# The ScalarE root step of the feature-major normalisations: a reciprocal square root activation instead of Sqrt

A Trainium2 kernel in raw Bass, reviewed for correctness before it was run.

## The reference

~~~python
import math
import jax, jax.numpy as jnp
from jax import lax
import numpy as np
D_MODEL = 1024
BATCH = 1
SEQ = 256
DEPTH = 2
N_MIXERS = 2
CONV_WIDTH = 31
SSM_GROUP = 16
SSM_GROUPS = D_MODEL // SSM_GROUP
SSM_STATE = 64
DT_MIN = 1e-3
DT_MAX = 1e-1
D_FF_DENSE = 2816
N_EXPERTS = 8
TOP_K = 2
D_FF_EXPERT = 3584
NORM_EPS = 1e-6
N_CONV_LAYERS = (DEPTH + 1) // 2
N_SSM_LAYERS = DEPTH // 2
kernel_name = "hybrid_conformer_s5_moe_adaln"
F32 = jnp.float32
def rms_norm(x, g):
    x32 = x.astype(F32)
    y = x32 * lax.rsqrt(jnp.mean(x32 * x32, axis=-1, keepdims=True) + NORM_EPS)
    return (y * g.astype(F32)).astype(x.dtype)
def layer_norm(x, g, b):
    x32 = x.astype(F32)
    mu = jnp.mean(x32, axis=-1, keepdims=True)
    xc = x32 - mu
    var = jnp.mean(xc * xc, axis=-1, keepdims=True)
    return (xc * lax.rsqrt(var + NORM_EPS) * g.astype(F32) + b.astype(F32)).astype(x.dtype)
def conformer_conv(h, w_pw1, b_pw1, w_dw, b_dw, ln_g, ln_b, w_pw2, b_pw2):
    u = h @ w_pw1 + b_pw1
    a, g = jnp.split(u, 2, axis=-1)
    u = a * jax.nn.sigmoid(g)
    u = lax.conv_general_dilated(
        u, w_dw[:, None, :].astype(u.dtype),
        window_strides=(1,), padding=[(CONV_WIDTH - 1, 0)],
        dimension_numbers=("NWC", "WIO", "NWC"),
        feature_group_count=D_MODEL) + b_dw
    u = jax.nn.silu(layer_norm(u, ln_g, ln_b))
    return u @ w_pw2 + b_pw2
def _ssm_combine(left, right):
    ar_i, ai_i, br_i, bi_i = left
    ar_j, ai_j, br_j, bi_j = right
    ar = ar_j * ar_i - ai_j * ai_i
    ai = ar_j * ai_i + ai_j * ar_i
    br = ar_j * br_i - ai_j * bi_i + br_j
    bi = ar_j * bi_i + ai_j * br_i + bi_j
    return (ar, ai, br, bi)
def s5_layer(h, a_re, a_im, log_dt, b_re, b_im, c_re, c_im, d_skip, w_glu, b_glu):
    nb, ns, _ = h.shape
    h32 = h.astype(F32)
    u = h32.reshape(nb, ns, SSM_GROUPS, SSM_GROUP)
    dt = jnp.exp(log_dt.astype(F32))[:, None]
    lam_re = a_re.astype(F32)
    lam_im = a_im.astype(F32)
    mag = jnp.exp(dt * lam_re)
    ab_re = mag * jnp.cos(dt * lam_im)
    ab_im = mag * jnp.sin(dt * lam_im)
    den = lam_re * lam_re + lam_im * lam_im
    f_re = ((ab_re - 1.0) * lam_re + ab_im * lam_im) / den
    f_im = (ab_im * lam_re - (ab_re - 1.0) * lam_im) / den
    br = b_re.astype(F32)
    bim = b_im.astype(F32)
    bb_re = f_re[..., None] * br - f_im[..., None] * bim
    bb_im = f_re[..., None] * bim + f_im[..., None] * br
    bu_re = jnp.einsum("bsgc,gpc->bsgp", u, bb_re)
    bu_im = jnp.einsum("bsgc,gpc->bsgp", u, bb_im)
    a_seq_re = jnp.broadcast_to(ab_re[None, None], (1, ns, SSM_GROUPS, SSM_STATE))
    a_seq_im = jnp.broadcast_to(ab_im[None, None], (1, ns, SSM_GROUPS, SSM_STATE))
    _, _, st_re, st_im = lax.associative_scan(
        _ssm_combine, (a_seq_re, a_seq_im, bu_re, bu_im), axis=1)
    y = (jnp.einsum("bsgp,gcp->bsgc", st_re, c_re.astype(F32))
         - jnp.einsum("bsgp,gcp->bsgc", st_im, c_im.astype(F32)))
    y = y.reshape(nb, ns, D_MODEL) + d_skip.astype(F32) * h32
    y = jax.nn.gelu(y)
    z = y @ w_glu.astype(F32) + b_glu.astype(F32)
    za, zg = jnp.split(z, 2, axis=-1)
    return (za * jax.nn.sigmoid(zg)).astype(h.dtype)
def swiglu(t, w_gate, w_up, w_down):
    return (jax.nn.silu(t @ w_gate) * (t @ w_up)) @ w_down
def moe_swiglu(h, w_router, b_router, w_gate, w_up, w_down):
    nb, ns, d = h.shape
    t = h.reshape(nb * ns, d)
    logits = (t @ w_router + b_router).astype(F32)
    top_vals, top_idx = lax.top_k(logits, TOP_K)
    top_w = jax.nn.softmax(top_vals, axis=-1)
    gates = jnp.sum(jax.nn.one_hot(top_idx, N_EXPERTS, dtype=F32) * top_w[..., None], axis=1)
    out = jnp.zeros((nb * ns, d), F32)
    for e in range(N_EXPERTS):
        out = out + gates[:, e:e + 1] * swiglu(t, w_gate[e], w_up[e], w_down[e]).astype(F32)
    return out.reshape(nb, ns, d).astype(h.dtype)
def setup_inputs(seed: int = 0) -> dict:
    key = jax.random.key(seed)
    ks = iter(jax.random.split(key, 40))
    D, G, P = D_MODEL, SSM_GROUPS, SSM_STATE
    def nrm(shape, scale):
        return jax.random.normal(next(ks), shape, F32) * scale
    def gain(shape):
        return 1.0 + nrm(shape, 0.01)
    nA, nB = N_CONV_LAYERS, N_SSM_LAYERS
    inp = {}
    inp["x"] = nrm((BATCH, SEQ, D), 1.0)
    inp["c"] = nrm((BATCH, D), 1.0)
    inp["mod_w"] = nrm((DEPTH, D, 6 * D), D ** -0.5)
    inp["mod_b"] = nrm((DEPTH, 6 * D), 0.01)
    inp["norm1_g"] = gain((DEPTH, D))
    inp["norm2_g"] = gain((DEPTH, D))
    inp["conv_w_pw1"] = nrm((nA, D, 2 * D), D ** -0.5)
    inp["conv_b_pw1"] = nrm((nA, 2 * D), 0.01)
    inp["conv_w_dw"] = nrm((nA, CONV_WIDTH, D), CONV_WIDTH ** -0.5)
    inp["conv_b_dw"] = nrm((nA, D), 0.01)
    inp["conv_ln_g"] = gain((nA, D))
    inp["conv_ln_b"] = nrm((nA, D), 0.01)
    inp["conv_w_pw2"] = nrm((nA, D, D), D ** -0.5)
    inp["conv_b_pw2"] = nrm((nA, D), 0.01)
    inp["ssm_a_re"] = -0.5 * jnp.exp(nrm((nB, G, P), 0.01))
    inp["ssm_a_im"] = math.pi * jnp.arange(P, dtype=F32)[None, None, :] + nrm((nB, G, P), 0.01)
    inp["ssm_log_dt"] = jax.random.uniform(next(ks), (nB, G), F32,
                                           math.log(DT_MIN), math.log(DT_MAX))
    inp["ssm_b_re"] = nrm((nB, G, P, SSM_GROUP), (2 * SSM_GROUP) ** -0.5)
    inp["ssm_b_im"] = nrm((nB, G, P, SSM_GROUP), (2 * SSM_GROUP) ** -0.5)
    inp["ssm_c_re"] = nrm((nB, G, SSM_GROUP, P), (2 * P) ** -0.5)
    inp["ssm_c_im"] = nrm((nB, G, SSM_GROUP, P), (2 * P) ** -0.5)
    inp["ssm_d"] = nrm((nB, D), 1.0)
    inp["ssm_w_glu"] = nrm((nB, D, 2 * D), D ** -0.5)
    inp["ssm_b_glu"] = nrm((nB, 2 * D), 0.01)
    inp["ffn_w_gate"] = nrm((nA, D, D_FF_DENSE), D ** -0.5)
    inp["ffn_w_up"] = nrm((nA, D, D_FF_DENSE), D ** -0.5)
    inp["ffn_w_down"] = nrm((nA, D_FF_DENSE, D), D_FF_DENSE ** -0.5)
    inp["moe_w_router"] = nrm((nB, D, N_EXPERTS), D ** -0.5)
    inp["moe_b_router"] = nrm((nB, N_EXPERTS), 0.01)
    inp["moe_w_gate"] = nrm((nB, N_EXPERTS, D, D_FF_EXPERT), D ** -0.5)
    inp["moe_w_up"] = nrm((nB, N_EXPERTS, D, D_FF_EXPERT), D ** -0.5)
    inp["moe_w_down"] = nrm((nB, N_EXPERTS, D_FF_EXPERT, D), D_FF_EXPERT ** -0.5)
    inp["final_norm_g"] = gain((D,))
    return inp
def reference(x, c, mod_w, mod_b, norm1_g, norm2_g,
              conv_w_pw1, conv_b_pw1, conv_w_dw, conv_b_dw, conv_ln_g, conv_ln_b,
              conv_w_pw2, conv_b_pw2,
              ssm_a_re, ssm_a_im, ssm_log_dt, ssm_b_re, ssm_b_im, ssm_c_re, ssm_c_im,
              ssm_d, ssm_w_glu, ssm_b_glu,
              ffn_w_gate, ffn_w_up, ffn_w_down,
              moe_w_router, moe_b_router, moe_w_gate, moe_w_up, moe_w_down,
              final_norm_g):
    cond = jax.nn.silu(c.astype(F32))
    h = x
    for i in range(DEPTH):
        j = i // N_MIXERS
        mod = cond @ mod_w[i].astype(F32) + mod_b[i].astype(F32)
        sh1, sc1, g1, sh2, sc2, g2 = jnp.split(mod[:, None, :], 6, axis=-1)
        y = (rms_norm(h, norm1_g[i]).astype(F32) * (1.0 + sc1) + sh1).astype(h.dtype)
        if i % N_MIXERS == 0:
            y = conformer_conv(y, conv_w_pw1[j], conv_b_pw1[j], conv_w_dw[j], conv_b_dw[j],
                               conv_ln_g[j], conv_ln_b[j], conv_w_pw2[j], conv_b_pw2[j])
        else:
            y = s5_layer(y, ssm_a_re[j], ssm_a_im[j], ssm_log_dt[j], ssm_b_re[j], ssm_b_im[j],
                         ssm_c_re[j], ssm_c_im[j], ssm_d[j], ssm_w_glu[j], ssm_b_glu[j])
        h = (h.astype(F32) + g1 * y.astype(F32)).astype(x.dtype)
        y = (rms_norm(h, norm2_g[i]).astype(F32) * (1.0 + sc2) + sh2).astype(h.dtype)
        if i % 2 == 0:
            y = swiglu(y, ffn_w_gate[j], ffn_w_up[j], ffn_w_down[j])
        else:
            y = moe_swiglu(y, moe_w_router[j], moe_b_router[j],
                           moe_w_gate[j], moe_w_up[j], moe_w_down[j])
        h = (h.astype(F32) + g2 * y.astype(F32)).astype(x.dtype)
    return rms_norm(h, final_norm_g)
_drawn_inputs = setup_inputs
def setup_inputs(seed=0):
    import zlib
    import numpy as np
    out = dict(_drawn_inputs(seed))
    spreads = {}
    factors = {'norm1_g': 10.049,
     'conv_b_pw1': 8.0,
     'conv_b_dw': 3.472,
     'conv_ln_g': 36.034,
     'conv_ln_b': 36.252,
     'conv_b_pw2': 26.352,
     'ssm_a_re': 64.0,
     'ssm_log_dt': 26.312,
     'ssm_b_im': 25.16,
     'ssm_c_re': 27.16,
     'ssm_b_glu': 29.186,
     'moe_b_router': 25.198,
     'final_norm_g': 30.593,
     'norm2_g': 7.226,
     'ssm_a_im': 8.0,
     'ssm_b_re': 8.0,
     'ssm_c_im': 8.0}
    for name, (base, spread) in spreads.items():
        noise = np.random.default_rng([zlib.crc32(name.encode()), seed]).standard_normal(out[name].shape)
        drawn = base * np.exp(spread * noise) if base else spread * noise
        out[name] = __import__('jax').numpy.asarray(drawn.astype(out[name].dtype))
    for name, factor in factors.items():
        out[name] = (out[name] * factor).astype(out[name].dtype)
    return out
~~~

## The kernel before

This version passed the check below.

Parts that the change does not touch are left out, as marked.

~~~python
from contextlib import ExitStack
import numpy as np
import concourse.bass as bass
from concourse import mybir
F32 = mybir.dt.float32
F32R = mybir.dt.float32r
I32 = mybir.dt.int32
ACT = mybir.ActivationFunctionType
ALU = mybir.AluOpType
AX = mybir.AxisListType
P = 128
D, T, DEPTH = 1024, 256, 2
KC = D // P
TB = T // P
TAPS = 31
PE_TAPS, POOL_TAPS = 2, 8
S5_TURNS = {2: (0, 1), 4: (2, 3, 4), 6: (5, 6, 7)}
S5_LAST = (8, 9, 10, 11)
TAP_RING = 4
GROUPS, GC, NS = 64, 16, 64
TILES = GROUPS * NS // P
H = T // 2
NG = 8
FD, FE, NE = 2816, 3584, 8
FBLOCKS = FD // 256
EPS = 1e-6
EARLY_SLOTS = 4
SH1, SC1, G1, SH2, SC2, G2 = range(6)
MOD_ORDER = [(0, SC1), (0, SH1), (0, SC2), (0, SH2), (0, G1), (0, G2),
             (1, SC1), (1, SH1), (1, G1), (1, SC2), (1, SH2), (1, G2)]
CONV_MODS, NORM_MODS, FFN_MODS, S5_MODS = 2, 4, 6, 8
FFN_MOD_BLOCKS = (2, 4, 6, 8)
# ... lines 33 to 52 left out
STREAM = early_stream()
SHIFT = -len(STREAM) % EARLY_SLOTS
WHERE = {(k, i): n for n, (k, i) in enumerate(STREAM)}
DMAS_OF = {"mod": 1, "pw1": 2, "pw2": 1, "gu": 2, "down": 1, "glu": 2}
# ... lines 57 to 74 left out
UNITS = split_units()
UNIT = {x: n for n, x in enumerate(UNITS)}
# ... lines 77 to 80 left out
FT = FE // 512
# ... lines 82 to 88 left out
HALVES = expert_halves()
NH = len(HALVES)
AT = {x: n for n, x in enumerate(HALVES)}
RAW_SLOTS = 14
HI_SLOTS, LO_SLOTS = 3, 2
assert NH % RAW_SLOTS == 0 and NH % HI_SLOTS == 0 and NH % LO_SLOTS == 0
HW = 2048
T_AFTER = {AT[("U", j + 1, 1)]: j for j in range(FT - 1)}
T_AFTER[AT[("D", FT - 3, 1)]] = FT - 1
NCOMB = 2 * TB
COMB_AFTER = {AT[("U", m, 1)]: m for m in range(NCOMB)}
COMB_SLOTS = list(COMB_AFTER)
SEL_T_AFTER = AT[("U", 4, 1)]
GATHER_AFTER = {AT[("D", FT - 3, 1)]: 0, AT[("D", FT - 2, 1)]: 1}
MAX_WIDE = 3
MAX_ITEMS = NE + 1
MAX_ROWS = NE + MAX_WIDE + 1
MAGIC = 1.5 * 2.0 ** 23
LOG2E = 1.4426950408889634
LN2_HI, LN2_LO = 0.693359375, -2.12194440e-4
TWO_PI = [6.28125, 0.0019350051879882812, 3.0199159819567e-7]
EXP_COEF = [1.0 / 5040, 1.0 / 720, 1.0 / 120, 1.0 / 24, 1.0 / 6, 0.5, 1.0]
ROWS = {}
# ... lines 112 to 122 left out
ROW_TILES = [96, 128, TAPS * KC - 128, 112, 96]
def trunk(nc, x, c, mod_w, mod_b, norm1_g, norm2_g, w_pw1, b_pw1, w_dw, b_dw, ln_g, ln_b, w_pw2,
# ... lines 125 to 127 left out
    with ctx:
        BASE = 16512
        def at(name, shape, offset, dtype=F32):
            return nc.alloc_sbuf_tensor_at(name, shape, dtype, offset=BASE + offset)
        def sem(name):
            return ctx.enter_context(nc.semaphore(name))
        KB = 1024
# ... lines 135 to 137 left out
        LOW = 80 * KB
# ... lines 139 to 151 left out
        B = 112 * KB
        x_tok = at("x_tok", [P, TB, D], B)
        PAD = T + TAPS - 1
# ... lines 155 to 189 left out
        M = 192 * KB
# ... lines 191 to 203 left out
        iota_t = at("iota_t", [P, H], M + 6976)
        nrm = at("nrm", [P, 3, T], M + 8000)
        modacc_s5 = at("modacc_s5", [P, 512], M + 8000)
        sel = at("sel", [P, TB, P], M + 8000)
# ... lines 208 to 217 left out
        R = M + 15168
# ... lines 219 to 236 left out
        psum = [ctx.enter_context(nc.psum_tensor(f"bank{n}", [P, 512], F32)) for n in range(8)]
# ... lines 238 to 274 left out
        ab_ready = sem("ab_ready")
        sq_ready, sum_ready, var_ready, std_ready = (sem(n) for n in ("sq_ready", "sum_ready", "var_ready", "std_ready"))
        raw_ready, y_ready = sem("raw_ready"), sem("y_ready")
        pair_done, sig_ready, pair_used = sem("pair_done"), sem("sig_ready"), sem("pair_used")
# ... lines 279 to 319 left out
        TABLES_AT = [0, 4, 4] + [3] * 8
# ... lines 321 to 329 left out
        CONSUMED = {"mod_part": mod_part, "pair_done": pair_done,
# ... lines 331 to 333 left out
        DVE_FROM = PE_TAPS + POOL_TAPS
# ... lines 335 to 352 left out
        ROW_NAMES = sorted(ROWS, key=lambda name: name != "c")
# ... lines 354 to 382 left out
                                     src.rearrange("(k p) n -> p k n", p=P)).then_inc(a, 16)
                elif kind == "gu":
                    for g, w in enumerate((w_gate, w_up)):
                        src = w[0, :, i * 256:(i + 1) * 256]
                        sp.dma_start(early(n, KC)[:, :, g * 256:(g + 1) * 256],
                                     src.rearrange("(k p) n -> p k n", p=P)).then_inc(a, 16)
                elif kind == "pw2":
                    src = w_pw2[0, :, i * 512:(i + 1) * 512]
                    sp.dma_start(early(n, KC), src.rearrange("(k p) n -> p k n", p=P)).then_inc(a, 16)
                else:
                    src = w_down[0, i * 256:(i + 1) * 256, :]
                    sp.dma_start(early(n, 4)[:, 0:2, :], src.rearrange("(k p) n -> p k n", p=P)).then_inc(a, 16)
            def half(e, n):
                kind, j, h = HALVES[n]
                s = n % RAW_SLOTS
                e1 = bass.ds(e, 1)
                if kind == "D":
                    src = e_down[0, e1, j * 512 + h * 256:j * 512 + (h + 1) * 256, :]
                    src = src.rearrange("e (k p) n -> p (e k) n", p=P)
                    dst = ring[:, s * HW:(s + 1) * HW].rearrange("p (k n) -> p k n", k=2)
                else:
                    w = e_gate if kind == "G" else e_up
                    src = w[0, e1, h * 512:(h + 1) * 512, j * 512:(j + 1) * 512]
                    src = src.rearrange("e (k p) n -> p (e k) n", p=P)
                    dst = ring[:, s * HW:(s + 1) * HW].rearrange("p (k n) -> p k n", k=4)
                sp.dma_start(dst, src).then_inc(raw_in[s], 16)
            for n in range(NH):
                if n < 2 * EARLY_SLOTS:
                    if n % 2 == 0:
                        m = len(STREAM) - EARLY_SLOTS + n // 2
                        name, count = consumed(m)
                        sp.wait_ge(CONSUMED[name], count)
                elif n >= RAW_SLOTS:
                    sp.wait_ge(lo_ready, n - RAW_SLOTS + 1)
                half(0, n)
            sp.wait_ge(items_ready, 1)
            total = sp.value_load(counts_i[0:1, 2:3], min_val=NE, max_val=MAX_ITEMS)
            with sp.Fori(1, total) as i:
                e = sp.value_load(order_i[0:1, bass.ds(i, 1)], min_val=0, max_val=NE - 1)
                for n in range(NH):
                    sp.wait_ge(lo_ready, i * NH + (n - RAW_SLOTS + 1))
                    half(e, n)
            sp.wait_ge(lo_ready, total * NH)
            sp.dma_start(fin_g[:, :], final_g.rearrange("(a n) -> a n", a=1).broadcast_to([P, D])).then_inc(fg_in, 16)
            for tb in range(TB):
                sp.wait_ge(fin_ready, tb + 1)
                sp.dma_start(out[0, tb * P:(tb + 1) * P, :], acc[:, tb, :]).then_inc(out_done, 16)
            sp.wait_ge(out_done, 16 * TB)
        @block.gpsimd
        def _(pool):
            pool.memset(ident[:, :], 0.0).then_inc(pool_own, 1)
            pool.memset(ones[:, :], 1.0).then_inc(consts, 1)
            pool.wait_ge(pool_own, 1)
            pool.affine_select(out=ident[:, :], in_=ident[:, :], compare_op=ALU.not_equal, fill=1.0,
                               base=0, pattern=[[-1, P]], channel_multiplier=1).then_inc(consts, 1)
            pool.iota(iota_t[:, :], pattern=[[2, H]], base=0, channel_multiplier=0,
                      allow_small_or_imprecise_dtypes=True).then_inc(consts, 1)
            pool.memset(upad[:, :, 0:TAPS - 1], 0.0).then_inc(ones_pad, 1)
            for n in range(2):
                pool.memset(bblk[n][:, :, :], 0.0).then_inc(ones_pad, 1)
            pool.iota(iota_e[:, :], pattern=[[1, NE]], base=0, channel_multiplier=0,
                      allow_small_or_imprecise_dtypes=True).then_inc(consts, 1)
            def b_parts(fr, fi):
                for t, (f, w) in enumerate(((fr, 0), (fi, 1), (fr, 1), (fi, 0))):
                    pool.tensor_tensor(btmp[t][:, :, :], sp5[:, f, :].unsqueeze(2).broadcast_to([P, TILES, GC]),
                                       braw[w][:, :, :], ALU.mult).then_inc(weighed, 1)
            def b_blocks(weights, adds, blocks):
                pool.wait_ge(weighed, weights)
                pool.wait_ge(tapsum_ready, adds)
                for g in range(2):
                    pr, cr = slice(64 * g, 64 * g + 64), slice(GC * g, GC * g + GC)
                    pool.tensor_tensor(bblk[0][pr, :, cr], btmp[0][pr, :, :], btmp[1][pr, :, :], ALU.subtract).then_inc(blk_ready, 1)
                    blocks += 1
                    pool.wait_ge(blk_ready, blocks)
                    pool.tensor_tensor(bblk[1][pr, :, cr], btmp[2][pr, :, :], btmp[3][pr, :, :], ALU.add).then_inc(blk_ready, 1)
                    blocks += 1
                    pool.wait_ge(blk_ready, blocks)
            pool.wait_ge(f_ready, 1)
            pool.wait_ge(s5b_in, 32)
            b_parts(3, 4)
            for q in range(KC * POOL_TAPS):
                n, k = q // POOL_TAPS, q % POOL_TAPS
                if k == 0:
                    if n == 1:
                        pool.wait_ge(ones_pad, 3)
                        b_blocks(4, POOL_TAPS - 1, 0)
                    if n == 2:
                        pool.wait_ge(s5c_in, 32)
                        for c2 in range(2):
                            for g in range(2):
                                pool.tensor_scalar(cblk[c2][:, :, g * NS:(g + 1) * NS], craw[c2][:, :, :],
                                                   masks[:, 2 * c2 + g:2 * c2 + g + 1], None, ALU.mult).then_inc(blk_ready, 1)
                    if n == 4:
                        pool.wait_ge(blk_ready, 4)
                        b_parts(17, 18)
                    if n == 5:
                        pool.wait_ge(blk_t, 4)
                        b_blocks(8, 5 * (POOL_TAPS - 1), 8)
                    continue
                if k == 1 and n >= 2:
                    pool.wait_ge(conv_ready, n - 1)
                pool.wait_ge(tapped_ready, q + 1)
                o = tapsum[:, n % 2, :]
                if k > 1:
                    pool.wait_ge(tapsum_ready, tap_adds(q) - 1)
                pool.tensor_tensor(o, tapped[:, (q - 1) % TAP_RING, :] if k == 1 else o,
                                   tapped[:, q % TAP_RING, :], ALU.add).then_inc(tapsum_ready, 1)
            pool.wait_ge(trig_out, 1)
            pool.wait_ge(y_ready, 3 * KC)
            pool.wait_ge(blk_c, 12)
            own = 1
            ctv = [cT[c2][:, :, :].rearrange("p k (q c) -> p (k q) c", c=32) for c2 in range(2)]
            cav = [caT[c2][:, :, :].rearrange("p k (q c) -> p (k q) c", c=32) for c2 in range(2)]
            ar, ai = (sp5[:, f, :].unsqueeze(2).broadcast_to([P, TILES, 32]) for f in (9, 16))
            for n, i in enumerate(S5_TABLE_ORDER):
                if n == 6:
                    pool.tensor_tensor(cav[0], ctv[0], ar, ALU.mult).then_inc(pool_own, 1)
                    pool.tensor_tensor(cts[:, :, :], ctv[1], ai, ALU.mult).then_inc(pool_own, 1)
                    own += 2
                    pool.wait_ge(pool_own, own)
                    pool.tensor_tensor(cav[0], cav[0], cts[:, :, :], ALU.add).then_inc(s5_weights, 1)
                if n == 12:
                    pool.wait_ge(s5_weights, 1)
                    pool.tensor_tensor(cav[1], ctv[1], ar, ALU.mult).then_inc(pool_own, 1)
                    pool.tensor_tensor(cts[:, :, :], ctv[0], ai, ALU.mult).then_inc(pool_own, 1)
                    own += 2
                    pool.wait_ge(pool_own, own)
                    pool.tensor_tensor(cav[1], cav[1], cts[:, :, :], ALU.subtract).then_inc(s5_weights, 1)
                if n == 18:
                    pool.memset(dodd[:, :, :], 0.0).then_inc(pool_own, 1)
                    for kc in range(KC):
                        pool.tensor_scalar(ddiag[:, kc, :], ident[:, :], col("ssm_d", kc), None, ALU.mult).then_inc(s5_weights, 1)
                    own += 1
                if n == 22:
                    pool.wait_ge(dt_ready, 1)
                    pool.wait_ge(tab_ready, n - 2)
                    for qq in range(4):
                        rq = slice(32 * qq, 32 * qq + 32)
                        pool.wait_ge(s5_weights, 2 + KC + qq)
                        pool.tensor_tensor(dodd[rq, :, rq], dtc[rq, :, :], ddiag[rq, :, rq], ALU.add).then_inc(s5_weights, 1)
                    pool.wait_ge(s5_weights, 2 + KC + 4)
                pool.tensor_scalar(tabs[:, n, :], iota_t[:, :], sp5[:, 10, i:i + 1], MAGIC,
                                   ALU.mult, ALU.add).then_inc(pool_own, 1)
                own += 1
                pool.wait_ge(pool_own, own)
                pool.tensor_scalar(tabs[:, n, :], tabs[:, n, :], MAGIC, None, ALU.subtract).then_inc(rnd_ready, 1)
                if n >= 2:
                    pool.wait_ge(sin_ready, n - 1)
                    pool.tensor_scalar(tabc[:, n - 2, :], tabc[:, n - 2, :], -2.0, 1.0,
                                       ALU.mult, ALU.add).then_inc(tab_ready, 1)
            for n in (TILES - 2, TILES - 1):
                pool.wait_ge(sin_ready, n + 1)
                pool.tensor_scalar(tabc[:, n, :], tabc[:, n, :], -2.0, 1.0,
                                   ALU.mult, ALU.add).then_inc(tab_ready, 1)
            pool.wait_ge(tab_ready, TILES)
            parts = 0
            for g in range(NG):
                pool.wait_ge(scan_ready, 8 * (g + 1))
                xr, xi = xrot[:, g % 2, 0, :, :], xrot[:, g % 2, 1, :, :]
                tc, ts = tabc[:, 4 * g:4 * g + 4, :], tabs[:, 4 * g:4 * g + 4, :]
                for c2, (t0, t1, op) in enumerate(((tc, ts, ALU.subtract), (ts, tc, ALU.add))):
                    if g == NG - 1 and c2:
                        break
                    s = prod[:, g % 2, c2, :, :]
                    if g >= 2:
                        pool.wait_ge(prod_used, 2 * (g - 2) + c2 + 1)
                    if parts:
                        pool.wait_ge(prod_p, parts // 2)
                    pool.tensor_tensor(s, t0, xr, ALU.mult).then_inc(part_ready, 1)
                    pool.tensor_tensor(part[:, :, :], t1, xi, ALU.mult).then_inc(part_ready, 1)
                    parts += 2
                    pool.wait_ge(part_ready, parts)
                    pool.tensor_tensor(s, s, part[:, :, :], op).then_inc(prod_p, 1)
            pool.iota(iota_s[:, :], pattern=[[1, P]], base=0, channel_multiplier=0,
                      allow_small_or_imprecise_dtypes=True).then_inc(consts, 1)
            pool.memset(tri[:, :], 1.0).then_inc(pool_own, 1)
            pool.wait_ge(pool_own, own + 1)
            pool.affine_select(out=tri[:, :], in_=tri[:, :], compare_op=ALU.is_ge, fill=0.0,
                               base=0, pattern=[[1, P]], channel_multiplier=-1).then_inc(consts, 1)
        @block.scalar
        def _(act):
            load_rows(act, ROW_NAMES[0::2])
            act.dma_start(x_tok[:, 1, :], x[0, P:2 * P, :]).then_inc(x_in, 16)
            for n, k in enumerate(ROW_TILES):
                act.wait_ge(rows_t, 4 if n < 4 else 5)
                act.activation(cols[:, n, 0:k], psum[0 if n < 4 else 1][:, (n % 4) * P:(n % 4) * P + k],
                               ACT.Copy).then_inc(cols_ready, 1)
            act.wait_ge(cols_ready, 4)
            act.activation(cond[:, :, :], colv("c", 0, KC).unsqueeze(2).broadcast_to([P, KC, 32]),
                           ACT.Silu).then_inc(cond_ready, 1)
            for n in range(4):
                act.wait_ge(x_t, n + 1)
                act.activation(hT[:, 2 * n:2 * n + 2, :], psum[4 + n % 2][:, :].rearrange("p (k t) -> p k t", k=2),
                               ACT.Copy).then_inc(h_ready, 1)
            def squares(src, dst, ready, first):
                for kc in range(KC):
                    act.wait_ge(ready, first(kc))
                    act.activation(dst[:, kc, :], src[:, kc, :], ACT.Square).then_inc(sq_ready, 1)
            def root(k):
                act.wait_ge(var_ready, k + 1)
                act.activation(nrm[:, 1, :], nrm[:, 0, :], ACT.Sqrt).then_inc(std_ready, 1)
            def split_hi(u):
                t = WHERE[UNITS[u][:2]]
                act.wait_ge(arr[slot_of(t)], arrived_count(t))
                if u >= 2:
                    name, count = unit_used(u - 2)
                    act.wait_ge(CONSUMED[name], count)
                w, _, hi = unit_views(u)
                act.activation(hi, w, ACT.Copy).then_inc(ehi_ready, 1)
            def y_split_hi(dst, g, ready, count):
                act.wait_ge(ready, count)
                act.activation(dst[:, 4 * g:4 * g + 4, :], yT[:, 4 * g:4 * g + 4, :], ACT.Copy).then_inc(yhi_ready, 1)
            def shifted(k, func, gain, shift, src, split=False):
                for kc in range(KC):
                    act.wait_ge(raw_ready, k * KC + kc + 1)
                    act.activation(yT[:, kc, :], src[:, kc, :], func, scale=gain(kc),
                                   bias=shift(kc)).then_inc(y_ready, 1)
                    if split and kc % 4 == 3:
                        y_split_hi(y_hi, kc // 4, y_ready, k * KC + kc + 1)
            def mod_copy(m):
                act.wait_ge(mod_part, m + 1)
                bank, _, dst = mod_place(m)
                if m >= 2:
                    act.wait_ge(mod_sum, m - 1)
                act.activation(dst, bank[:, :].rearrange("p (a n) -> p a n", a=2), ACT.Copy).then_inc(mod_acc, 1)
            def mod_vector(k):
                act.wait_ge(mod_sum, 2 * k + 2)
                act.activation(modraw[:, k, :], mod_place(2 * k)[1][:, 0:KC], ACT.Copy).then_inc(mod_raw, 1)
            def s5_copies(ns):
                for n in ns:
                    act.wait_ge(blk_t, n + 1)
                    src = psum[3 + 3 * (n % 2)][:, :].rearrange("p (k s) -> p k s", k=4)
                    dst = (abT + cT + bbT)[n // 2][:, (n % 2) * 4:(n % 2) * 4 + 4, :]
                    act.activation(dst, src, ACT.Copy).then_inc(blk_c, 1)
            squares(hT, sq, h_ready, lambda kc: kc // 2 + 1)
            root(0)
            act.wait_ge(trig_in, 1)
            act.activation(sp5[:, 11, :], sp5[:, 8, :], ACT.Sin).then_inc(trig, 1)
            act.activation(sp5[:, 12, :], sp5[:, 8, :], ACT.Sin, scale=0.5).then_inc(trig, 1)
            for k in range(CONV_MODS):
                mod_copy(2 * k)
                mod_copy(2 * k + 1)
                mod_vector(k)
            act.wait_ge(modc_ready, 2)
            act.wait_ge(ab_ready, 1)
            shifted(0, ACT.Identity, lambda kc: ab[:, 0, kc:kc + 1], lambda kc: mc(0, SH1, kc), yT)
            def diagonals(n):
                if n >= 2:
                    act.wait_ge(taps_done, n - 1)
                for k in range(PE_TAPS):
                    ins = act.activation(diag[:, n % 2, k, :], ident[:, :], ACT.Copy, scale=dw(k, n))
                ins.then_inc(diag_made, 1)
            def products(n):
                act.wait_ge(pair_used, n + 1)
                for k in range(POOL_TAPS):
                    q = n * POOL_TAPS + k
                    if q >= TAP_RING:
                        act.wait_ge(tapsum_ready, tap_adds(q - TAP_RING))
                    act.activation(tapped[:, q % TAP_RING, :], upad[:, n, PE_TAPS + k:PE_TAPS + k + T],
                                   ACT.Copy, scale=dw(PE_TAPS + k, n)).then_inc(tapped_ready, 1)
            def sigmoids(k0, bias):
                if k0 == 0:
                    act.wait_ge(var_ready, 1)
                    diagonals(0)
                for n in range(KC):
                    act.wait_ge(pair_done, k0 + n + 1)
                    if k0 + n >= 2:
                        act.wait_ge(pair_used, k0 + n - 1)
                    act.activation(tmp[:, n % 2, 0:T], psum[4 + n % 2][:, T:2 * T], ACT.Sigmoid,
                                   bias=bias(n)).then_inc(sig_ready, 1)
                    if k0 == 0 and n % 2:
                        m = 2 * CONV_MODS + n // 2
                        mod_copy(m)
                    if k0 == 0:
                        s5_copies(S5_TURNS.get(n, ()))
                    if k0 == 0 and n + 1 < KC:
                        diagonals(n + 1)
                    if k0 == 0:
                        products(n)
                    if k0 == 0 and n % 4 == 3:
                        mod_vector(m // 2)
                    if k0 and n + 2 < KC:
                        split_hi(UNIT[("glu", 0, 0)] + n + 2)
            sigmoids(0, lambda n: col("b_pw1", KC + n))
            s5_copies(S5_LAST)
            split_hi(0)
            split_hi(1)
            squares(conv, sq, cent_ready, lambda kc: kc + 1)
            root(1)
            mod_copy(2 * NORM_MODS)
            mod_copy(2 * NORM_MODS + 1)
            shifted(1, ACT.Silu, lambda kc: col("ln_g", kc), lambda kc: col("ln_b", kc), conv, split=True)
            mod_vector(NORM_MODS)
            act.activation(cond_late[:, :, :], cond[:, :, :], ACT.Copy).then_inc(cond_ready, 1)
            act.wait_ge(ab_ready, 3)
            for n in range(KC):
                act.wait_ge(pw2_done, n + 1)
                if n >= 2:
                    act.wait_ge(h2_ready, n - 1)
                act.activation(tmp[:, n % 2, 0:T], psum[4 + n % 2][:, 0:T], ACT.Identity,
                               scale=mc(0, G1, n), bias=ab[:, 2, n:n + 1]).then_inc(pw2_tmp, 1)
                if n in (1, 3, 5):
                    split_hi(n // 2 + 2)
            squares(hT, conv, h2_ready, lambda kc: kc + 1)
            split_hi(5)
            root(2)
            mod_copy(2 * NORM_MODS + 2)
            mod_copy(2 * NORM_MODS + 3)
            shifted(2, ACT.Identity, lambda kc: ab[:, 1, kc:kc + 1], lambda kc: mc(0, SH2, kc), yT, split=True)
            mod_vector(NORM_MODS + 1)
            def sin_tables(n):
                act.wait_ge(frac_ready, n + 1)
                act.activation(tabs[:, n, :], tabc[:, n, :], ACT.Sin, scale=6.2831840).then_inc(act_own, 1)
                if n >= 2:
                    act.wait_ge(sin_ready, n - 1)
                act.activation(nrm[:, n % 2, 0:H], tabc[:, n, :], ACT.Sin, scale=3.14159265).then_inc(act_own, 1)
                act.wait_ge(act_own, 2 * n + 2)
                act.activation(tabc[:, n, :], nrm[:, n % 2, 0:H], ACT.Square).then_inc(sin_ready, 1)
            made = 0
            for b in range(FBLOCKS):
                for f in (2 * b, 2 * b + 1):
                    act.wait_ge(gu_done, f + 1)
                    if f >= 2:
                        act.wait_ge(hid_ready, f - 1)
                    act.activation(tmp[:, f % 2, 0:T], psum[4 + f % 2][:, 0:T], ACT.Silu).then_inc(gsil, 1)
                    split_hi(UNIT[("gu", b, f % 2)] + 2)
                    act.wait_ge(hid_ready, f + 1)
                    if f >= 4:
                        act.wait_ge(down_used, f - 3)
                    act.activation(hid_hi[:, f % 4, :], hid[:, f % 4, :], ACT.Copy).then_inc(hidhi_ready, 1)
                if b in FFN_MOD_BLOCKS:
                    m = 2 * FFN_MODS + FFN_MOD_BLOCKS.index(b)
                    mod_copy(m)
                for n in range(TABLES_AT[b]):
                    if 0 < b < FBLOCKS - 1 and n == TABLES_AT[b] - 1:
                        split_hi(UNIT[("down", b - 1, 0)] + 2)
                    sin_tables(made)
                    made += 1
                if b in FFN_MOD_BLOCKS and m % 2:
                    mod_vector(m // 2)
            squares(hT, sq, h3_ready, lambda kc: kc + 1)
            root(3)
            act.wait_ge(ab_ready, 4)
            shifted(3, ACT.Identity, lambda kc: ab[:, 3, kc:kc + 1], lambda kc: mc(1, SH1, kc), yT)
            def gelus(m):
                act.wait_ge(prod_used, 4 * m + 4)
                for k in range(2):
                    kc = 2 * m + k
                    act.activation(yT[:, kc, :].rearrange("p (j r) -> p r j", r=2),
                                   psum[4 + m % 2][:, k * T:(k + 1) * T].rearrange("p (r j) -> p r j", r=2),
                                   ACT.Gelu_apprx_tanh).then_inc(z_ready, 1)
                if m % 2:
                    y_split_hi(z_hi, m // 2, z_ready, 2 * m + 2)
            for g in range(NG):
                mod_copy(2 * S5_MODS + g)
                if g % 2:
                    mod_vector(S5_MODS + g // 2)
                elif g:
                    gelus(g // 2 - 1)
            split_hi(UNIT[("glu", 0, 0)])
            gelus(3)
            assert UNIT[("glu", 0, 1)] % 2 == 0
            split_hi(UNIT[("glu", 0, 1)])
            sigmoids(KC, lambda n: col("b_glu", KC + n))
            act.dma_start(wr[:, :, :], w_router[0].rearrange("(k p) e -> p k e", p=P)).then_inc(wr_in, 16)
            act.dma_start(bcol[:, :], b_router.rearrange("a e -> e a")).then_inc(wr_in, 16)
            squares(hT, sq_late, h4_ready, lambda kc: kc + 1)
            root(4)
            for n in range(2):
                act.wait_ge(g2_done, n + 1)
                act.activation(g2_row[:, n * 512:(n + 1) * 512], psum[4 + n][:, :], ACT.Copy).then_inc(g2row_ready, 1)
            act.wait_ge(ab_ready, 5)
            shifted(4, ACT.Identity, lambda kc: ab[:, 4, kc:kc + 1], lambda kc: mc(1, SH2, kc), yT)
            act.wait_ge(zeros_ready, 1)
            for tb in range(TB):
                act.activation(selT[:, tb * P:(tb + 1) * P], zeros[:, :], ACT.Copy).then_inc(act_own, 1)
            for n in range(8):
                if n == 4:
                    act.wait_ge(log_done, 1)
                    act.activation(logT[:, :], psum[6][0:NE, 0:T], ACT.Identity, bias=bcol[:, :]).then_inc(logT_ready, 1)
                act.wait_ge(tok_t, n + 1)
                src = psum[n % 4][:, :]
                dst = (acc if n < 4 else y_tok)[:, (n // 2) % 2, (n % 2) * 512:(n % 2) * 512 + 512]
                act.activation(dst, src, ACT.Copy).then_inc(tok_c, 1)
            act.wait_ge(exp2_in, 1)
            act.activation(rt[:, 4, :, 1], rt[:, 4, :, 0], ACT.Exp).then_inc(exp2, 1)
            act.wait_ge(items_ready, 1)
            narrow = act.value_load(counts_i[0:1, 0:1], min_val=NE - MAX_WIDE, max_val=NE)
            wide = act.value_load(counts_i[0:1, 1:2], min_val=0, max_val=MAX_WIDE)
            def y_high(i, h):
                act.wait_ge(yx_ready, i * 2 + (h + 1))
                if h:
                    act.wait_ge(comb_done, i * NCOMB + 2)
                act.activation(yx_hi[:, :], y_exp[:, h * 512:(h + 1) * 512], ACT.Copy).then_inc(yxh_ready, 1)
            with act.Fori(0, narrow) as i:
                for n in range(NH):
                    s = n % RAW_SLOTS
                    act.wait_ge(raw_in[s], (i * (NH // RAW_SLOTS) + (n // RAW_SLOTS + 1)) * 16)
                    act.wait_ge(hi_used, i * NH + n + 1)
                    act.activation(whi[:, n % HI_SLOTS, :], ring[:, s * HW:(s + 1) * HW],
                                   ACT.Copy).then_inc(hi_ready, 1)
# ... lines 784 to 844 left out
            act.wait_ge(fin_var, 1)
            act.activation(now[:, 2:4], now[:, 6:8], ACT.Sqrt).then_inc(fin_std, 1)
        @block.vector
        def _(v):
# ... lines 849 to 896 left out
            def variance(k):
                v.wait_ge(sum_ready, k + 1)
                v.tensor_scalar(nrm[:, 0, :], psum[7][:, 0:T], 1.0 / D, EPS, ALU.mult, ALU.add).then_inc(var_ready, 1)
            def rsqrt(k):
                v.wait_ge(std_ready, k + 1)
                link(v.reciprocal(nrm[:, 2, :], nrm[:, 1, :]))
                link(v.tensor_tensor(nrm[:, 1, :], nrm[:, 0, :], nrm[:, 2, :], ALU.mult))
                link(v.scalar_tensor_tensor(nrm[:, 1, :], nrm[:, 1, :], -0.5, nrm[:, 2, :], ALU.mult, ALU.mult))
                link(v.scalar_tensor_tensor(nrm[:, 1, :], nrm[:, 1, :], 1.5, nrm[:, 2, :], ALU.add, ALU.mult))
            def split_lo(u):
                v.wait_ge(ehi_ready, u + 1)
# ... lines 908 to 913 left out
            def scaled(dst, src):
                for kc in range(KC):
                    v.tensor_tensor(dst[:, kc, :], src[:, kc, :], nrm[:, 1, :], ALU.mult).then_inc(raw_ready, 1)
            def mod_bias(k):
                l, m = MOD_ORDER[k]
# ... lines 919 to 958 left out
            DVE_STEPS = TAPS - DVE_FROM + 2
# ... lines 960 to 988 left out
            v.wait_ge(mean_sum, 1)
            link(v.tensor_scalar(nrm[:, 2, :], psum[6][:, 0:T], 1.0 / D, None, ALU.mult))
            for kc in range(KC):
                v.tensor_tensor(conv[:, kc, :], conv[:, kc, :], nrm[:, 2, :], ALU.subtract).then_inc(cent_ready, 1)
            split_lo(1)
            variance(1)
# ... lines 995 to 1719 left out
_INS = ["x", "c", "mod_w", "mod_b", "norm1_g", "norm2_g", "conv_w_pw1", "conv_b_pw1", "conv_w_dw",
# ... lines 1721 to 1724 left out
def kernel(**inputs):
# ... lines 1726 to 1731 left out
    for name in _INS:
        a = _np.ascontiguousarray(inputs[name])
        arrays[f"in_{name}_dram"] = a
        args.append(nc.dram_tensor(f"in_{name}_dram", a.shape, _mybir.dt.from_np(a.dtype),
                                   kind="ExternalInput").ap())
    o = nc.dram_tensor("out_dram", (1, T, D), F32, kind="ExternalOutput").ap()
# ... lines 1738 to 1741 left out
~~~

## The change

Each of the five RMS/layer norms over the feature-major activations takes its variance from `nrm[:, 0, :]`, gets a root on ScalarE, and lets VectorE refine it into `1/sqrt(var + eps)`. The change has ScalarE evaluate the reciprocal square root directly with `ACT.Abs_reciprocal_sqrt`. The operands, the buffer and the `var_ready` / `std_ready` handshake stay as they were, and the VectorE Newton step still polishes the table's result.

~~~diff
--- before.py
+++ after.py
@@ -579,9 +579,9 @@
                     act.wait_ge(ready, first(kc))
                     act.activation(dst[:, kc, :], src[:, kc, :], ACT.Square).then_inc(sq_ready, 1)
             def root(k):
                 act.wait_ge(var_ready, k + 1)
-                act.activation(nrm[:, 1, :], nrm[:, 0, :], ACT.Sqrt).then_inc(std_ready, 1)
+                act.activation(nrm[:, 1, :], nrm[:, 0, :], ACT.Abs_reciprocal_sqrt).then_inc(std_ready, 1)
             def split_hi(u):
                 t = WHERE[UNITS[u][:2]]
                 act.wait_ge(arr[slot_of(t)], arrived_count(t))
                 if u >= 2:
~~~

## The check

The check is the build for the chip, then a run in the instruction-level simulator with its race detector on. The run must end, and the outputs must be finite and agree with the reference within bounds. The ways it can end:

A. it passes
B. a data race: two accesses to the same memory (SBUF, PSUM or DRAM) that nothing orders, a PSUM bank conflict among them
C. a semaphore race: a wait that different increments can meet, or an increment or clear that is not ordered with a wait and can change what the wait sees
D. deadlock or hang: instructions wait on each other for ever, whether the build finds the cycle, the simulator stops, or the run times out
E. NaN or inf turns up in an output or on the way
F. wrong values: finite, but they differ from the reference by more than the check allows
G. a read of memory that was never written or still holds another tile's data, or an access out of bounds
H. the build refuses the kernel: no space, an operand or instruction that the hardware rules do not allow, or a check of the builder such as low-precision accumulation
I. the chip stops the program with an error

## The review, before the run

**What the consumer expects (least trusted).** `root(k)` writes `nrm[:, 1, :]`. Its reader is `rsqrt(k)` on VectorE, which the diff leaves alone:

- `v.reciprocal(nrm[:, 2, :], nrm[:, 1, :])`
- `nrm1 = nrm0 * nrm2`
- `nrm1 = (nrm1 * -0.5) * nrm2`
- `nrm1 = (nrm1 + 1.5) * nrm2`

Let v = `nrm[:, 0, :]`. Before, `nrm1` = sqrt(v), so `nrm2` = 1/sqrt(v). The Newton step then gives (1.5 − 0.5·v·r²)·r = r, the wanted value.

After, `nrm1` is already 1/sqrt(v), and the retained reciprocal turns it back into sqrt(v). The step returns (1.5 − 0.5·v²)·sqrt(v). This equals 1/sqrt(v) only at v = 1, and Newton cannot repair a seed that far off.

**Numbers, norm by norm.**

- k = 0: x is N(0,1) over 1024 channels, so v = 1 + e with |e| around 0.04. The error is second order, about 1.5·e², or 0.3 %. This norm nearly hides the fault.
- k = 1 (layer norm after the depthwise conv): `norm1_g` is about 10, so u is about 11.7 rms and about 8 after the gate. The 31 taps keep that scale, so v is about 64. The result is (1.5 − 2048)·8 ≈ −1.6e4 where 0.125 is wanted. Centred values of about 8 become 1.3e5, and `ln_g` of about 36 makes them 4.7e6. After Silu, pw2 and the gate G1 (about 0.6), hT is about 2e6 rms.
- k = 2: v is about 4e12, which still fits. The result is about −0.5·v^2.5 ≈ −1.6e31. `scaled` multiplies by hT and reaches about 3e37 rms. `shifted(2, ...)` then multiplies by `ab[:, 1, kc]`, about 7·(1+sc2), giving about 3e38 rms against an fp32 limit of 3.4e38. Many elements become ±inf there.
- Were that estimate ten times too high, the dense FFN's silu(gate)·up would multiply two values near 1e37 and overflow anyway.
- Once inf exists, the hi/lo splits compute inf − inf, and the matmuls sum infinities of both signs. NaN follows in hT, in the later norms and in the router logits.

A merely finite mismatch is therefore unlikely. The non-finite values arise in layer 0, before the router's `value_load` counts could misbehave.

**Semaphores.** There are five calls, `root(0)` to `root(4)`. Each waits `var_ready >= k + 1` and increments `std_ready` once; `rsqrt` waits `std_ready >= k + 1`. The counts are unchanged and no other increment is added. Safe.

**Races and buffers.** The activation reads `nrm[:, 0, :]` and writes `nrm[:, 1, :]`, the same bytes as before, with the same ordering. The reuse of `nrm` by `sin_tables` and by the aliases `modacc_s5` and `sel` is unaffected. The step itself touches no PSUM bank. Safe.

**Uninitialised reads, shapes, dtypes.** All fp32, [P, T], and written before being read. Safe.

**Domain of the function.** v is a mean square plus EPS, hence positive. The table function itself yields neither a zero division nor a sign problem.

**Build.** The Trainium skill's page "ScalarE: Activation LUTs" warns about `Rsqrt` and `Reciprocal` accuracy; this is another enum member. It may need one more table set while the final norm still uses `ACT.Sqrt`. With Silu, Sin, Sigmoid, Gelu and Exp that is about seven sets. The page "ScalarE activation tables" puts the limit at eight per NEFF. A refusal of the function remains a small possibility.

**Final norm.** `act.activation(now[:, 2:4], now[:, 6:8], ACT.Sqrt)` is separate and unchanged. It only receives values that are already bad.

Chances: A 1 %, B 1 %, C 1 %, D 2 %, E 79 %, F 9 %, G 1 %, H 5 %, I 1 %.

Forecast: E.

## The result

The version produced NaN or inf.

~~~text
NonfiniteError: yT_106 has 260 nonfinite elements, 0.79345703125%
~~~

## Why

**The fault.** The diff changes what `root(k)` hands over, but not what `rsqrt(k)` does with it. `root(k)` used to write sqrt(v) into `nrm[:, 1, :]`, with v = `nrm[:, 0, :]`. It now calls `ACT.Abs_reciprocal_sqrt`, which by its name gives 1/sqrt(v). The reader still begins with `link(v.reciprocal(nrm[:, 2, :], nrm[:, 1, :]))`, so `nrm[:, 2, :]` becomes sqrt(v) where 1/sqrt(v) is needed.

The next three lines form (1.5 − 0.5·v·r²)·r with r = `nrm[:, 2, :]`. For r = 1/sqrt(v) this returns r. For r = sqrt(v) it returns (1.5 − 0.5·v²)·sqrt(v), which is right only at v = 1. For large v it grows as −0.5·v^2.5.

**How the error grows** (estimates from the input scales):

- `rsqrt(0)`: x has unit variance, so v is near 1 and the error is small.
- `rsqrt(1)`: v is about 64. The factor is about −1.6e4 in place of 0.125. After `ln_g` of about 36, pw2 and the gate, `hT` is of the order of 2e6.
- `rsqrt(2)`: v is about 4e12, so the factor is about −1.6e31. `scaled` multiplies it by `hT`, giving about 3e37. The scale `ab[:, 1, kc]`, about 7·(1 + sc2), brings that near the fp32 limit of 3.4e38.

**The message.** 260 elements are 0.79345703125 % of 32768 = 128·256, which is one `yT[:, kc, :]` chunk. The count therefore fits a single instruction accessing one chunk.

If v is common to all partitions, as the sum over channels suggests, a non-finite `nrm` value would spoil whole columns of 128. 260 is not a multiple of 128, so some elements overflowed on their own, which fits finite factors that are too large.

The factor is about v^2.5 and v goes as the square of `hT`, so the output grows roughly as the sixth power of a token's size. The largest tokens cross the limit first, which fits a small share of the chunk.

**Repair.** None is shown. The smallest is to put `ACT.Sqrt` back in `root`; that line is the whole diff, and the version before it passed. Another keeps the new activation and replaces the reciprocal by a copy of `nrm[:, 1, :]` into `nrm[:, 2, :]`, so that the Newton lines get the seed they expect (not run). Either removes the cause and does not merely silence the check. The second also depends on the accuracy of the new function, about which nothing is shown.

The semaphores `var_ready` and `std_ready`, the buffer addresses and the final norm's own `ACT.Sqrt` have nothing to do with it.

**Not settled.** The text does not say which access to `yT` is meant. The scaling by `nrm` is the likely source of the values; the call of `scaled` for that norm is left out. The number 106 in the name is not explained. That the overflow belongs to the norm with k = 2 rests on the estimates: earlier values stay far below the limit, and a result that stayed finite here would be expected to overflow in the FFN product under another name.

## On a chip

It would do harm on a chip too: the wrong scale factor is plain arithmetic in the code, and the skill pages give both VectorE and ScalarE fp32 internal computation, so, if the activation there computes what its name says, the values are expected to overflow there as well. No run on a chip is shown.

## The review in hindsight

The review named both the cause and the letter. The deciding step was to read the unchanged consumer before judging the changed producer: "the retained reciprocal turns it back into sqrt(v)". The second was to carry real input scales through successive norms. Norm k = 0 alone would have suggested a 0.3 % error and a mild case of wrong values; v of about 64 at k = 1 and 4e12 at k = 2 led to overflow.

If the non-finite values come from the scaling before the `shifted(2, ...)` activation, the review's estimate of about 3e37 for that step was too low for its largest elements. At a sixth-power dependence this is a small miss. The forecast did not depend on that figure: it gave the FFN product as a second place where overflow would occur anyway.

It treated v as one number at k = 1 and at k = 2. Following the spread between tokens would have suggested that overflow begins in the largest tokens and not across the whole chunk.

## What to carry to other kernels

When a step's function is replaced by one that computes a different quantity (a root by its reciprocal), open every reader of the output buffer and check what it does first; unchanged operands and semaphores say nothing about meaning. A Newton step improves a seed that is near the right value and can make a distant one far worse, so write out its result for the new seed. Test the formula at the variances the real inputs give at every norm: where v is near 1 a swapped reciprocal almost disappears, and a later norm can turn it into overflow.
